# A change to a kernel

A Trainium2 kernel in Tile. Each change is traced through the code before it is run; then its result is given, and at the end why.

## The inputs

From the reference program:

~~~python
D_MODEL = 1024
BATCH = 1
SEQ = 512
DEPTH = 1
PLE_DIM = 256
CONV_WIDTH = 1024
CONV_K = 3
N_HEADS = 4
QK_DIM = 1024
V_DIM = 2048
DK = QK_DIM // N_HEADS
DV = V_DIM // N_HEADS
CHUNK = 64
EPS = 1e-6
SPLIT_SIZES = (CONV_WIDTH, CONV_WIDTH, CONV_WIDTH, CONV_WIDTH,
               QK_DIM, QK_DIM, V_DIM, V_DIM, V_DIM, N_HEADS, N_HEADS,
               D_MODEL, D_MODEL)
N_IN = sum(SPLIT_SIZES)
SPLIT_POINTS = tuple(int(s) for s in np.cumsum(SPLIT_SIZES)[:-1])
kernel_name = "hybrid_shortconv_mlstm_gated_merge"
_drawn_inputs = setup_inputs
def setup_inputs(seed: int = 0) -> dict:
    key = jax.random.key(seed)
    ks = jax.random.split(key, 16)
    nrm = jax.random.normal
    f32 = jnp.float32
    x = nrm(ks[0], (BATCH, SEQ, D_MODEL), f32)
    p = nrm(ks[1], (DEPTH, BATCH, SEQ, PLE_DIM), f32)
    g_mix = 1.0 + 0.02 * nrm(ks[2], (DEPTH, D_MODEL), f32)
    w_in = nrm(ks[3], (DEPTH, D_MODEL, N_IN), f32) * D_MODEL ** -0.5
    conv_w = nrm(ks[4], (DEPTH, CONV_K, CONV_WIDTH), f32) * CONV_K ** -0.5
    conv_b = 0.02 * nrm(ks[5], (DEPTH, CONV_WIDTH), f32)
    w_a_out = nrm(ks[6], (DEPTH, CONV_WIDTH, D_MODEL), f32) * CONV_WIDTH ** -0.5
    gb_noise = 0.1 * nrm(ks[7], (DEPTH, 2 * N_HEADS), f32)
    f_offset = jnp.concatenate([jnp.zeros((N_HEADS,), f32), jnp.linspace(3.0, 6.0, N_HEADS, dtype=f32)])
    b_gates = gb_noise + f_offset
    g_head = 1.0 + 0.02 * nrm(ks[8], (DEPTH, V_DIM), f32)
    w_b_out = nrm(ks[9], (DEPTH, V_DIM, D_MODEL), f32) * V_DIM ** -0.5
    w_o = nrm(ks[10], (DEPTH, D_MODEL, D_MODEL), f32) * D_MODEL ** -0.5
    g_ple = 1.0 + 0.02 * nrm(ks[11], (DEPTH, D_MODEL), f32)
    w_ple_gate = nrm(ks[12], (DEPTH, D_MODEL, D_MODEL), f32) * D_MODEL ** -0.5
    w_ple = nrm(ks[13], (DEPTH, PLE_DIM, D_MODEL), f32) * PLE_DIM ** -0.5
    g_final = 1.0 + 0.02 * nrm(ks[14], (D_MODEL,), f32)
    return {"x": x, "p": p, "g_mix": g_mix, "w_in": w_in, "conv_w": conv_w,
            "conv_b": conv_b, "w_a_out": w_a_out, "b_gates": b_gates,
            "g_head": g_head, "w_b_out": w_b_out, "w_o": w_o, "g_ple": g_ple,
            "w_ple_gate": w_ple_gate, "w_ple": w_ple, "g_final": g_final}
def setup_inputs(seed=0):
    import zlib
    import numpy as np
    out = dict(_drawn_inputs(seed))
    spreads = {}
    factors = {'g_mix': 4.185,
     'conv_b': 44.696,
     'g_head': 64.0,
     'g_ple': 64.0,
     'g_final': 8.251,
     'p': 8.0,
     'w_ple_gate': 8.0,
     'w_ple': 8.0}
    for name, (base, spread) in spreads.items():
        noise = np.random.default_rng([zlib.crc32(name.encode()), seed]).standard_normal(out[name].shape)
        drawn = base * np.exp(spread * noise) if base else spread * noise
        out[name] = __import__('jax').numpy.asarray(drawn.astype(out[name].dtype))
    for name, factor in factors.items():
        out[name] = (out[name] * factor).astype(out[name].dtype)
    return out
~~~

## The kernel

This version passes the check below. Parts that the changes do not touch are left out, as marked.

~~~python
from collections import deque
from contextlib import ExitStack
import concourse.bass as bass
import concourse.tile as tile
from concourse import mybir
from concourse.masks import make_identity
from concourse._compat import with_exitstack
F32 = mybir.dt.float32
F32R = mybir.dt.float32r
AF = mybir.ActivationFunctionType
ALU = mybir.AluOpType
P = 128
S = 512
NT = S // P
D = 1024
KT = D // P
PLE = 256
NH = 4
# ... lines 19 to 25 left out
HC = 4
HH = HC // 2
CW = 512
NRAW = 4
@with_exitstack
def hybrid_block(ctx, tc, x, p, g_mix, w_in, conv_w, conv_b, w_a_out, b_gates, g_head,
# ... lines 32 to 36 left out
    const = ctx.enter_context(tc.tile_pool(name="const", bufs=1))
    wraw = ctx.enter_context(tc.tile_pool(name="wraw", bufs=NRAW))
    wsplit = ctx.enter_context(tc.tile_pool(name="wsplit", bufs=2))
    ps_mm = ctx.enter_context(tc.tile_pool(name="ps_mm", bufs=4, space=bass.MemoryType.PSUM))
    ps_x = ctx.enter_context(tc.tile_pool(name="ps_x", bufs=4, space=bass.MemoryType.PSUM))
    dram = ctx.enter_context(tc.tile_pool(name="dram", bufs=1, space=bass.MemoryType.DRAM))
    def open_pool(name, bufs=1, **kw):
        c = tc.tile_pool(name=name, bufs=bufs, reuse_waits="tile", **kw)
        return c, c.__enter__()
    def close(*cs):
        for c in cs:
            c.__exit__(None, None, None)
    w_in_v = w_in[0].rearrange("(kt p) n -> p kt n", p=P)
    w_a_v = w_a_out[0].rearrange("(kt p) n -> p kt n", p=P)
    w_b_v = w_b_out[0].rearrange("(kt p) n -> p kt n", p=P)
    w_o_v = w_o[0].rearrange("(kt p) n -> p kt n", p=P)
    w_pg_v = w_ple_gate[0].rearrange("(kt p) n -> p kt n", p=P)
    w_ple_v = w_ple[0].rearrange("(kt p) n -> p kt n", p=P)
    chunks, operands = [], []
    H2 = S // 2
    def chunk(view, k0, pieces):
        got, pos = [], 0
        for c, n in pieces:
            got.append((view[:, k0:k0 + HC, c:c + n], slice(0, HC), slice(pos, pos + n)))
            pos += n
        chunks.append(got)
        return len(chunks) - 1
    def block(view, pieces, halves=(0, HC)):
        for k0 in halves:
            operands.append((chunk(view, k0, pieces), []))
    def pair(view, p1, p2, on_dve=0):
        where = ((p1, 0), (p2, 0), (p1, HC), (p2, HC)) if on_dve == 2 else ((p1, 0), (p1, HC), (p2, 0), (p2, HC))
        b11, b21, b12, b22 = (chunk(view, k, p) for p, k in where)
        if on_dve == 2:
            b12, b21 = b21, b12
        e2, e3 = (dve if on_dve >= n else None for n in (2, 1))
        t3 = [(b12, b22, e3)]
        operands.extend([(b11, [(b11, b12, e2)]), (b21, [] if e3 else t3), (b11, [(b11, b22, e2)]),
                         (b22, t3 if e3 else []), (b11, [(b11, b21, None)]), (b12, []), (b11, [])])
    chunks.append([(w_ple_v[:, k:k + 1, n * CW:(n + 1) * CW], slice(2 * n + k, 2 * n + k + 1), slice(0, CW))
                   for n in range(2) for k in range(2)])
    operands.append((0, []))
    qk_block = lambda h: block(w_in_v, [(Q + h * DK, DK), (K + h * DK, DK)])
    qk_block(1)
    qk_block(0)
    for h in range(NH):
        pair(w_in_v, [(V + h * DV, DV)], [(O + h * DV, DV)])
        if h % 2 == 0:
            pair(w_in_v, [(ZB + h * DV, DV)], [(ZB + (h + 1) * DV, DV)])
            pair(w_in_v, [((GB, GA)[h // 2], CW)], [((GB, GA)[h // 2] + CW, CW)], 2)
        elif h == 1:
            pair(w_in_v, *([(Q + i * DK, DK), (K + i * DK, DK)] for i in (2, 3)), 1)
    for c in range(0, KT * P, 2 * P):
        pair(w_in_v, *([(o + c, 2 * P) for o in os] for os in ((XA, CA), (BA, ZA))), 1)
    for n in range(2):
        block(w_a_v, [(n * CW, CW)])
    b11, b21, b22, b12 = ([chunk(w_b_v, (2 * g + r) * HC, [(n * CW, CW)]) for g in range(2)]
# ... lines 94 to 107 stand in the diff
        for to, c, eng in add:
            last_use[to] = i
            if eng is not None:
                last_use[c] = i
    state = {"raw": 0, "split": 0, "use": 0}
    raws, splits, pieces, active, fresh = {}, {}, deque(), [], []
    def load_raw(between=None):
        i = state["raw"]
        state["raw"] += 1
        raws[i] = spare[i] if i in spare else wraw.tile([P, HC, CW], F32, name=f"wraw{i}", tag="wraw")
        for src, ks, cs in chunks[i]:
# ... lines 119 to 124 stand in the diff
            if (spare[i] is None) if i in spare else (sum(c not in spare for c in raws) >= NRAW):
                break
            load_raw()
    def split_tiles(i, h):
        parts = [wsplit.tile([P, HH, CW], F32R, name=f"w{u}{i}{h}", tag=f"w{u}{h}", align_bytes=256)
                 for u in ("hi", "lo")]
        splits.setdefault(i, []).append(parts)
        return raws[operands[i][0]][:, HH * h:HH * h + HH, :], *parts
# ... lines 133 to 145 stand in the diff
        for c in [c for c in raws if last_use[c] == i]:
            del raws[c]
        load_free()
    def queue_split():
        i = state["split"]
        if i < len(operands):
            state["split"] = i + 1
            pieces.extend((i, h) for h in range(2))
    def next_operand(follow=True):
        i = state["use"]
        state["use"] += 1
        while pieces:
            split_half(*pieces.popleft())
        if follow:
            queue_split()
        got = splits.pop(i)
        return [[got[kt // HH][u][:, kt % HH, :] for kt in range(HC)] for u in range(2)]
    def tick():
# ... lines 164 to 167 left out
        active[:] = [g for g in active if not next(g, True)] + new
    def step(*some):
        tick()
        fresh.extend(g for g in some if g is not None)
    def drain():
        while active or fresh:
            tick()
    def mm3(ps, a, b, first, last, **kw):
        pe.matmul(ps, lhsT=a[0], rhs=b[0], start=first, stop=False, **kw)
        pe.matmul(ps, lhsT=a[0], rhs=b[1], start=False, stop=False, **kw)
        pe.matmul(ps, lhsT=a[1], rhs=b[0], start=False, stop=last, **kw)
    def cut(hi, lo, src, scale=None):
        if scale is None:
            act.activation(hi, src, AF.Copy)
            dve.tensor_tensor(lo, src, hi.bitcast(F32), ALU.subtract)
        else:
            act.activation(hi, src, AF.Copy, scale=scale)
            dve.scalar_tensor_tensor(lo, src, scale, hi.bitcast(F32), ALU.mult, ALU.subtract)
    def newton(e, a, r):
        dve.tensor_tensor(e, a, r, ALU.mult)
        dve.tensor_tensor(e, e, r, ALU.mult)
        dve.tensor_scalar(e, e, -0.5, 1.5, ALU.mult, ALU.add)
    ident = const.tile([P, P], F32, name="ident")
    make_identity(nc, ident)
# ... lines 192 to 199 left out
    nmr = const.tile([64, S], F32R, name="nmr", align_bytes=256)
    pool.memset(nmr.bitcast(F32), 0.0)
    sel = const.tile([64, NH, P], F32R, name="sel", align_bytes=256)
    pool.memset(sel.bitcast(F32), 0.0)
    ple_d = dram.tile([P, NT, D], F32, name="ple_d")
    yt_d = [dram.tile([P, 2, HC, H2], F32, name=f"yt_d{h}") for h in range(NH)]
    qk_d = {h: dram.tile([P, 4, S], F32, name=f"qk_d{h}") for h in (1, 3)}
    sg_d = [dram.tile([P, NT, CW], F32, name=f"sg_d{g}") for g in range(4)]
    z_d = {h: dram.tile([P, NT, DV], F32, name=f"z_d{h}") for h in (1, 3)}
    hn_ctx, hnp = open_pool("hn", side="right")
    hn_hi = hnp.tile([P, KT, S], F32R, name="hn_hi", align_bytes=256)
    hn_lo = hnp.tile([P, KT, S], F32R, name="hn_lo", align_bytes=256)
    hn = (hn_hi, hn_lo)
    hs_ctx, hsp = open_pool("hs", side="right")
    hs = {i: [hsp.tile([P, HC, H2], F32R, name=f"hs{i}{u}", align_bytes=256) for u in range(2)] for i in (1, 0, 3, 2)}
    tp_ctx, tp = open_pool("temps")
    def temp(tag, name=None, dt=F32):
        return tp.tile([P, S], dt, name=name or tag, tag=tag, bufs={"c": 3}.get(tag, 2))
    order = ["ma", "mb"]
    def bank(m, tag=None):
        return ps_mm.tile([P, S], F32, name="mm", tag=tag or order[m // 2], bufs=2)
    def block_fm(post=None):
        pss = [None] * 4
        for c in range(2):
            w = next_operand()
            for m in range(4):
                if c == 0:
                    pss[m] = bank(m)
                for kt in range(HC):
                    mm3(pss[m], [u[kt][:, m * P:(m + 1) * P] for u in w], [u[:, c * HC + kt, :] for u in hn],
                        c == 0 and kt == 0, c == 1 and kt == HC - 1)
                step(post(m, pss[m]) if c == 1 else None)
    def block_tm(lhs, post):
        pss = [None] * NT
        for c, (parts, k0) in enumerate(lhs):
            w = next_operand()
            for t in range(NT):
                if c == 0:
                    pss[t] = bank(t)
                for kt in range(HC):
                    mm3(pss[t], [u[:, k0 + kt, t * P:(t + 1) * P] for u in parts], [u[kt] for u in w],
                        c == 0 and kt == 0, c == len(lhs) - 1 and kt == HC - 1)
                step(post(t, pss[t]) if c == len(lhs) - 1 else None)
    def strassen(lhs, sink, fm=False, groups=1, place=None):
        acc, bb, cc, sn, sv = ([None, None] for _ in range(5))
        def product(j, banks, tag, task):
            for g in range(groups):
                w = next_operand()
                x = lhs[j * groups + g]
                for i in range(2):
                    if tag and g == 0:
                        banks[i] = bank(i, tag)
                    for f in (range(2) if fm else (0,)):
                        for kt in range(HC):
                            if fm:
                                f0 = (2 * i + f) * P
                                o, a, b = banks[i][:, f * H2:(f + 1) * H2], [u[kt][:, f0:f0 + P] for u in w], [u[:, kt, :] for u in x]
                            else:
                                o, a, b = banks[i], [u[:, kt, i * P:(i + 1) * P] for u in x], [u[kt] for u in w]
                            mm3(o, a, b, bool(tag) and g == 0 and kt == 0 and f == 0, g == groups - 1 and kt == HC - 1,
                                skip_group_check=not tag or f > 0)
                    step(task(i) if g == groups - 1 else None)
        def snap(to, i, tag, src, scale):
            to[i] = temp(tag)
            act.activation(to[i], src, AF.Copy, scale=scale)
        def out(u, v, op, n, t):
            c = place(n, t) if place else temp("c")
            dve.tensor_tensor(c, u, v, op)
            return c
        def t1(i):
            snap(sn, i, "s", acc[i], 1.0)
            yield
        def t2(i):
            c = out(sn[i], bb[i], ALU.add, 0, i)
            yield
            yield from sink(0, i, c)
        def t3(i):
            snap(sv, i, "v", cc[i], 1.0)
            yield
        def t5(i):
            snap(sn, i, "s", acc[i], -1.0)
            c = out(sn[i], cc[i], ALU.subtract, 1, i)
            yield
            yield from sink(1, i, c)
        def t6(i):
            snap(sn, i, "s", acc[i], -1.0)
            c = out(sn[i], sv[i], ALU.subtract, 1, 2 + i)
            yield
            yield from sink(1, 2 + i, c)
        a, b = order
        product(0, acc, a, t1)
        product(1, bb, b, t2)
        product(2, cc, b, t3)
        product(3, cc, None, lambda i: None)
        product(4, acc, None, t5)
        product(5, acc, None, t6)
        product(6, acc, None, lambda i: sink(0, 2 + i, acc[i]))
        order.reverse()
    def sink_conv(c, u, v, ya, ct):
        w = [[cw[:, j * KT + c + f:j * KT + c + f + 1] for j in range(3)] for f in range(2)]
        b = [cb[:, c + f:c + f + 1] for f in range(2)]
        part = [slice(f * H2, (f + 1) * H2) for f in range(2)]
        held = {}
        def taps(f):
            to = v[:, part[f]]
            dve.tensor_scalar(to, u[:, f, 2:], w[f][2], None, ALU.mult)
            for j in range(2):
                dve.scalar_tensor_tensor(to, u[:, f, j:j + H2], w[f][j], to, ALU.mult, ALU.add)
        def put(src, h):
            if not ya:
                ya.extend(hp.tile([P, KT, S], F32R, name=f"ya{i}", tag=t, align_bytes=256) for i, t in enumerate(("qk", "vv")))
            to = [t[:, c:c + 2, h * H2:(h + 1) * H2] for t in ya]
            src = src.rearrange("p (f s) -> p f s", f=2)
            act.activation(to[0], src, AF.Copy)
            yield
            dve.tensor_tensor(to[1], src, to[0].bitcast(F32), ALU.subtract)
# ... lines 316 to 326 left out
        def second(i, src):
            if i == 0:
                for f in range(2):
                    dve.scalar_tensor_tensor(v[:, part[f]], v[:, part[f]], b[f], src[:, part[f]], ALU.add, ALU.mult)
                return
            z = temp("e", "cz")
# ... lines 333 to 337 left out
            yield from put(v, 0)
        def third(i, src):
# ... lines 340 to 342 left out
            z = temp("e", "cz")
# ... lines 344 to 348 left out
        def fourth(i, src):
            if i == 0:
                held["x"] = ct[1]
                act.activation(held["x"], src, AF.Copy)
                yield
                return
            dve.tensor_copy(u[:, :, :2], u[:, :, H2:])
# ... lines 356 to 361 left out
            for f in range(2):
                dve.scalar_tensor_tensor(g[:, part[f]], v[:, part[f]], b[f], g[:, part[f]], ALU.add, ALU.mult)
            yield
            yield from put(g, 1)
        def sink(n, t, src):
            yield from ((first, fourth), (second, third))[n][t // 2](t % 2, src)
        return sink
    start_ctx, sp = open_pool("start")
    pin = sp.tile([P, NT, PLE], F32, name="pin", tag="hsf0", align_bytes=256)
    p_v = p[0, 0].rearrange("(t p) c -> p t c", p=P)
    for i, queue in enumerate((nc.sync, nc.scalar)):
        queue.dma_start(pin[:, 2 * i:2 * i + 2, :], p_v[:, 2 * i:2 * i + 2, :])
    state["raw"] = 1
    raws[0] = wraw.tile([P, HC, CW], F32, name="wraw0", tag="wraw")
    def load_ple(n):
        for src, ks, cs in chunks[0][2 * n:2 * n + 2]:
            nc.sync.dma_start(raws[0][:, ks, cs], src)
    load_ple(0)
    dve.memset(hn_lo[:, 0, :].bitcast(F32), 0.0)
    warm = bank(2)
    def keep_warm(n):
        for _ in range(n):
            pe.matmul(warm, lhsT=hn_lo[:, 0, :P], rhs=hn_lo[:, 0, :], start=True, stop=True)
    keep_warm(6)
    pT = [sp.tile([P, 2, S], F32R, name=f"pT{i}", tag="pT" if i else "hsf1", align_bytes=256) for i in range(2)]
    wg = sp.tile([P, KT, P], F32R, name="wg", align_bytes=256)
    prow = sp.tile([64, P], F32, name="prow")
    wg_raw = sp.tile([P, KT, 2 * NH], F32, name="wg_raw")
    bg = sp.tile([NH, 2], F32, name="bg")
    ss = sp.tile([P, NT], F32, name="ss")
    tmp = [sp.tile([P, NT], F32, name=f"rtmp{i}") for i in range(3)]
    ples = [temp(u, f"ple{i}") for i, u in enumerate("cccessvv")]
    xin = sp.tile([P, NT, D], F32, name="xin", tag="xin")
    hnf = sp.tile([P, KT, S], F32, name="hnf")
    sq = hnf[:, 0:2, :].rearrange("p k s -> p (k s)")
# ... lines 397 to 408 left out
    nc.gpsimd.dma_start(wg_raw, w_in_v[:, :, IG:IG + 2 * NH])
# ... lines 410 to 415 left out
    gp = prm[:, 56:64]
    pool.memset(wg.bitcast(F32), 0.0)
    def turn_p(k):
        pt = bank(k)
# ... lines 420 to 432 left out
    def turn_x(k):
        pt = ps_x.tile([P, S], F32, name="pt", tag="x")
# ... lines 435 to 439 left out
    def keep_ple(t, n, ps, on_dve=False):
# ... lines 441 to 447 left out
    def split_quarter(q, e_lo):
        hi, lo = (u[:, q % HH, :] for u in splits[0][q // HH])
# ... lines 450 to 452 left out
    def quarter(q):
        hi, lo = (u[:, q % HH, :] for u in splits[0][q // HH])
# ... lines 455 to 459 left out
    hi, lo, raw = quarter(0)
# ... lines 461 to 477 left out
    pss = [ps_x.tile([P, S], F32, name="mmp", tag="x") for t in range(NT)]
# ... lines 479 to 486 left out
    for hi, lo, raw in quarters:
# ... lines 488 to 499 left out
    pss = [bank(t) for t in range(NT)]
    for k, t in [(0, 0), (0, 1), (0, 2), (0, 3), (1, 0), (1, 1), (1, 2)]:
        ple_part(pss[t], 1, k, t)
    pt = ps_x.tile([P, S], F32, name="pt", tag="x")
# ... lines 504 to 516 left out
        src = wg_raw[:, :, g * NH:(g + 1) * NH]
# ... lines 518 to 526 left out
    pss = [bank(m) for m in range(4)]
# ... lines 528 to 541 left out
    def left():
# ... lines 543 to 553 left out
        for i, src, scale in ((0, hsf[0], 1.0), (3, a12, 1.0), (1, hsf[1], -1.0), (2, a21, 1.0)):
# ... lines 555 to 562 left out
    def keep_qk(m, ps, wait=None):
        u = temp("eevv"[m], "qk_s")
        act.activation(u, ps, AF.Copy)
        if wait is None:
            nc.gpsimd.dma_start(qk_d[1][:, m, :], u)
        else:
            wait.append(u)
        yield
    rows = sp.tile([NH, 8, S], F32, name="rows", tag="xin")
    li, lf, la, u1, off, bcf, ul0f, mxf = (rows[:, i, :] for i in range(8))
# ... lines 573 to 578 left out
        for g, dst in enumerate((li, lf)):
            act.activation(dst, psg[64 + 32 * g:64 + 32 * g + NH, :], AF.Identity, bias=bg[:, g:g + 1])
        yield
        for g, dst in enumerate((li, lf)):
# ... lines 583 to 585 left out
        act.activation(la, la, AF.Exp, scale=-1.0)
# ... lines 587 to 635 left out
        for kt in range(HC):
# ... lines 637 to 639 left out
    def sink_gate(g):
        def sink(n, t, src):
# ... lines 642 to 650 left out
    POFF = [0, 512, 896, 1152]
# ... lines 652 to 655 left out
    def turn(h, y):
        yc = hp.tile([P, 2, 2, HC, H2], F32, name="yc", tag="vv", align_bytes=256)[:, 0]
        pts = {}
        for i in range(3):
            for v in range(2 * i - 2, 2 * i) if i else ():
                act.activation(yc[:, :, v, :], pts[v].rearrange("p (h s) -> p h s", h=2), AF.Copy,
                               scale=gh[:, 4 * h + v:4 * h + v + 1])
            for v in range(2 * i, 2 * i + 2) if i < 2 else ():
                pts[v] = ps_x.tile([P, S], F32, name="pty", tag="x")
# ... lines 665 to 670 left out
        both = hp.tile([P, 2, 4, S], F32R, name="qk", tag="qk", align_bytes=256)
        return [both[:, i] for i in range(2)]
    def recut(h, qk):
        for _ in range(7):
# ... lines 675 to 686 left out
    def scores(h, qk, pr, pp, done):
# ... lines 688 to 706 left out
        for k in range(NT + 3):
# ... lines 708 to 718 left out
            sl = {j: slice(POFF[j], POFF[j] + S - T0[j]) for j in range(k - 3, k) if 0 <= j < NT}
            if k - 2 in sl:
                act.activation(pr[0][:, sl[k - 2]], pp[:, sl[k - 2]], AF.Copy)
            if k - 3 in sl:
                dve.tensor_tensor(pr[1][:, sl[k - 3]], pp[:, sl[k - 3]], pr[0][:, sl[k - 3]].bitcast(F32), ALU.subtract)
            if k - 1 in sl:
                j = k - 1
                dve.scalar_tensor_tensor(pp[:, sl[j]], sc[j][:, T0[j]:], DK ** -0.5, e[j][:, T0[j]:], ALU.mult, ALU.mult)
            if k - 3 in sl and k - 3 > 0:
                pool.tensor_tensor(pp[:, T0[k - 3]:S], pp[:, T0[k - 3]:S], pp[:, sl[k - 3]], ALU.add)
# ... lines 729 to 731 left out
    def head(h, qk):
        vv = []
        def sink_qk(n, t, src):
            fs, ps = slice(2 * (t % 2), 2 * (t % 2) + 2), slice(t // 2 * H2, (t // 2 + 1) * H2)
            src = src.rearrange("p (f s) -> p f s", f=2)
            if n == 1:
                nc.gpsimd.dma_start(qk_d[h + 1][:, fs, ps], src)
                return
            if not qk:
                qk.extend(qk_tile())
            cut(*[u[:, fs, ps] for u in qk], src)
            yield
        if h == 2:
            strassen(hn_lhs, sink_qk, True)
        pr = [hq2.tile([P, 1280], F32R, name=f"pr{i}", align_bytes=256) for i in range(2)]
        pp = hq2.tile([P, 1280], F32, name="pp")
        gt = []
        def sink_vo(n, t, src):
            if n == 0:
                if not vv:
                    both = hp.tile([P, 2, NT, DV], F32R, name="vv", tag="vv", align_bytes=256)
                    vv.extend(both[:, i] for i in range(2))
                act.activation(vv[0][:, t, :], src, AF.Copy)
                if t < 2:
                    yield
                dve.tensor_tensor(vv[1][:, t, :], src, vv[0][:, t, :].bitcast(F32), ALU.subtract)
            elif h % 2:
                so = temp("e", "so")
# ... lines 760 to 764 left out
        def scored():
            both = hp.tile([P, 2, NT, DV], F32, name="gty", tag="qk", align_bytes=256)
            gt.extend(both[:, i] for i in range(2))
            if h % 2:
                nc.gpsimd.dma_start(gt[0], z_d[h])
        active.append(scores(h, qk, pr, pp, scored))
        strassen(hn_lhs, sink_vo)
# ... lines 772 to 779 left out
        def weighted_sum(t, ps):
            dve.tensor_scalar(y[:, t, :], ps, inv[:, t:t + 1], None, ALU.mult)
            junk = temp("e", "junk")
            act.activation(junk, y[:, t, :], AF.Square, accum_out=hss[:, t:t + 1])
            yield
        late = []
        for t in range(NT):
            ps = ps_x.tile([P, S], F32, name="pv", tag="x")
            for j in range(t + 1):
                mm3(ps, [ptile(u, j, t) for u in pr], [u[:, j, :] for u in vv], j == 0, j == t)
            if t == 1:
                psd = ps_x.tile([P, S], F32, name="psd", tag="x")
                for i in range(NT):
                    pe.matmul(psd[:, i:i + 1], lhsT=pp[:, i * P:(i + 1) * P], rhs=ones, start=True, stop=True)
            late.append(weighted_sum(t, ps))
            if t == 0:
                step()
            else:
                step(*([denominators(psd)] if t == 1 else []), *late)
# ... lines 799 to 801 left out
        def rsqrt():
            a, r, e = htmp
            dve.tensor_scalar(a, hss, 1.0 / DV, EPS, ALU.mult, ALU.add)
# ... lines 805 to 812 left out
        def sink_z(n, t, src):
            sz = temp("e", "sz")
# ... lines 815 to 825 left out
        active.append(rsqrt())
        if h % 2 == 0:
            strassen(hn_lhs, sink_z)
        return y
    def finish(h, y, wait):
        for _ in range(wait):
            yield
        yield from turn(h, y)
    hp_ctx, hp = open_pool("heads")
    hq_ctx, hq2 = open_pool("scores")
    qks = [qk_tile()] + [[] for _ in range(3)]
    for h in range(NH):
        y = head(h, qks[h])
        active.append(finish(h, y, 2 + h % 2))
        if h % 2 == 0:
            active.append(recut(h + 1, qks[h + 1]))
            strassen(hn_lhs, sink_gate(h))
    close(hq_ctx)
    ya = []
    mp_ctx, mp = open_pool("merge")
    m = mp.tile([P, NT, D], F32, name="m", tag="m")
    cv_ctx, cvp = open_pool("conv")
    cu = cvp.tile([P, 2, H2 + 2], F32, name="cu")
    cv = cvp.tile([P, S], F32, name="cv")
    ct = [m[:, 2 + i, CW:] for i in range(2)]
# ... lines 851 to 858 stand in the diff
    hsf = [hsf[:, g] for g in range(2)]
    units = {}
    def left_high(k):
        j, g = divmod(k, 2)
        a11, a21, a12, a22 = (yf[2 * g + r][:, v] for r, v in ((0, 0), (0, 1), (1, 0), (1, 1)))
        src = (a11, a12, hsf[g], a12, a11, a21, a22)[j]
        both = wbp.tile([P, 2, HC, H2], F32R, name=f"l{k}", tag=f"ring{k % 3}", align_bytes=256)
        units[k] = [both[:, u] for u in range(2)]
        scale = -1.0 if j == 4 else 1.0
        act.activation(units[k][0], src, AF.Copy, scale=scale)
        return lambda: dve.scalar_tensor_tensor(both[:, 1], src, scale, both[:, 0].bitcast(F32), ALU.mult, ALU.subtract)
    def left_first():
        for _ in range(5):
            yield
        for k in range(3):
            low = left_high(k)
            yield
            low()
            yield
        for g in range(2):
            (a11, a21), (a12, a22) = ([yf[2 * g + r][:, v] for v in range(2)] for r in range(2))
            dve.tensor_tensor(hsf[g], a22, a21, ALU.subtract)
            yield
            dve.tensor_tensor(a21, a11, a21, ALU.subtract)
            yield
            dve.tensor_tensor(a11, hsf[g], a11, ALU.add)
            yield
            if g == 0:
                dve.tensor_tensor(a12, a11, a12, ALU.subtract)
                yield
    def left_heads():
        yield
        for k in range(3, 14):
            yield
# ... lines 893 to 898 stand in the diff
            if k == 3:
                yield
                dve.tensor_tensor(yf[3][:, 0], yf[2][:, 0], yf[3][:, 0], ALU.subtract)
    sgb = deque()
    todo = deque((n, t) for n, ts in ((0, (0, 1)), (1, range(NT)), (0, (2, 3))) for t in ts)
    def load_gate(to):
        if todo:
            n, t = todo.popleft()
            nc.gpsimd.dma_start(to, sg_d[n][:, t, :])
            sgb.append(to)
    def gate_conv(n):
        sga = [temp(u, "sga") for u in "sscc"]
        for t in range(NT):
            nc.sync.dma_start(sga[t], sg_d[2 + n][:, t, :])
        def post(t, ps):
            dve.tensor_tensor(m[:, t, n * CW:(n + 1) * CW], sga[t], ps, ALU.mult)
            yield
        return post
    active.append(left_first())
    block_tm([(ya, 0), (ya, HC)], gate_conv(0))
    close(cv_ctx)
    sg_ctx, sgp = open_pool("gates")
# ... lines 921 to 938 stand in the diff
        dve.tensor_tensor(sg, sg, src, ALU.mult)
        dve.tensor_tensor(mc, mc, sg, ALU.add)
# ... lines 941 to 1014 stand in the diff
        dve.tensor_tensor(etot, ess[:, :, 0], ess[:, :, 1], ALU.add)
        dve.tensor_scalar(a, etot, 1.0 / D, EPS, ALU.mult, ALU.add)
        pool.tensor_tensor(r, a, mhalf, ALU.pow)
        yield
        newton(e, a, r)
# ... lines 1020 to 1040 stand in the diff
        for c in cs:
# ... lines 1042 to 1049 stand in the diff
        a, r, _ = (u[:, t:t + 1] for u in etmp)
        dve.tensor_scalar(a, fss[:, t, i:i + 1], 1.0 / D, base[:, t:t + 1], ALU.mult, ALU.add)
        pool.tensor_tensor(r, a, mhalf[:, :1], ALU.pow)
    def final_scale(t):
        a, r, e = (u[:, t:t + 1] for u in etmp)
        dve.scalar_tensor_tensor(e, r, a, r, ALU.mult, ALU.mult)
        dve.tensor_scalar(e, e, -0.5, 1.5, ALU.mult, ALU.add)
        dve.tensor_tensor(fs[:, t:t + 1], r, e, ALU.mult)
    def final(t, n, on_act=False):
# ... lines 1059 to 1065 stand in the diff
            dve.tensor_scalar(y, xg[:, t, :], f, None, ALU.mult)
        (nc.scalar if on_act else nc.sync).dma_start(out[0, t * P:(t + 1) * P, half[n]], y)
    pss = [bank(t) for t in range(NT)]
    for t in range(2):
        last_part(t, [0], 0, CW, pss[t])
    drain()
    for t in range(3):
        last_part(t, [1] if t < 2 else [0, 1], 0, CW, pss[t])
    psl = ps_x.tile([P, S], F32, name="mml", tag="x")
    last_part(3, [0, 1], 0, CW // 2, pss[3])
    last_part(3, [0, 1], CW // 2, CW, psl)
    dve.tensor_scalar(base, fss[:, :, 0], 1.0 / D, EPS, ALU.mult, ALU.add)
    q = [slice(CW, CW + CW // 2), slice(CW + CW // 2, D)]
    gated(pss[0], 0, half[1])
    squares(0, half[1], 1)
    power(0, 1)
    gated(pss[1], 1, half[1])
    squares(1, half[1], 1)
# ... lines 1084 to 1086 left out
        final(0, n)
    final_scale(1)
    for n in range(2):
        final(1, n)
    gated(pss[2], 2, half[1])
    squares(2, half[1], 1)
    power(2, 1)
    gated(pss[3][:, :CW // 2], 3, q[0])
    squares(3, q[0], 1)
    final_scale(2)
    final(2, 1)
    gated(psl[:, :CW // 2], 3, q[1])
    final(2, 0, True)
    squares(3, q[1], 2)
    dve.tensor_scalar(base[:, 3:4], fss[:, 3, 1:2], 1.0 / D, base[:, 3:4], ALU.mult, ALU.add)
    power(3, 2)
# ... lines 1103 to 1109 stand in the diff
    import numpy as np
    import concourse.bacc as bacc
    from concourse.bass_utils import run_bass_kernel_spmd as run
    nc = bacc.Bacc("TRN2", target_bir_lowering=False, num_devices=1)
    arrays, args = {}, []
    for name in _INS:
        a = np.ascontiguousarray(inputs[name])
        arrays[f"in_{name}"] = a
        args.append(nc.dram_tensor(f"in_{name}", a.shape, mybir.dt.from_np(a.dtype), kind="ExternalInput").ap())
    args.append(nc.dram_tensor("out_0", (1, S, D), F32, kind="ExternalOutput").ap())
    with tile.TileContext(nc) as tc:
        hybrid_block(tc, *args)
    r = run(nc, [arrays], core_ids=[0])
    return r.results[0]["out_0"]
~~~

## The check

Each version is built for the chip and then run in the instruction-level simulator with its race detector on. The run must end, and the outputs must be finite and agree with the reference within bounds. A version can fail by a data race, a semaphore race, a deadlock, NaN or inf, wrong values, a read of memory that it has not written, or a refusal by the build. The simulator fills memory that was never written with NaN and refuses most reads of bytes that still belong to an earlier tile. Tile gives a tile its slot at its first write; tiles of one tag take their slots in the order in which the code first writes them, while other ready work may be reordered; a deadlock over slots is found when the kernel is built. The race detector takes semaphore waits and drains, with what follows from them, as order. Queue order serves between TensorE's matmuls and transposes, except in the row-tile case below; on another engine it does not order a compute instruction's write after an earlier compute instruction's read, whatever the distance. It also counts as data races, when nothing orders them, two engines on one PSUM bank and 32-partition quadrant, reads included; two matmuls from different row tiles of one tiling mode into one bank and quadrant; and two Pool instructions in which different Q7 cores both read or both write the same 16 partitions, the cores being counted from each operand's start partition. A wait on an engine's compute instruction covers its earlier compute instructions. Most reads of SBUF or PSUM bytes last written under another tensor's name are refused, padding included.

## Change 1, to the kernel above

~~~diff
--- before.py
+++ after.py
@@ -94,14 +94,19 @@
                           for r, n in ((0, 0), (1, 0), (1, 1), (0, 1)))
     spare = {b12[0]: None}
     adds = {0: [(b11, b12, 0, None)], 1: [(b11, b12, 1, None)], 4: [(b11, b22, 0, None)], 5: [(b11, b22, 1, None)],
-            7: [(b12, b22, 0, dve)], 8: [(b11, b21, 0, None)], 9: [(b12, b22, 1, dve), (b11, b21, 1, None)]}
+            7: [(b12, b22, 0, pool)], 8: [(b11, b21, 0, None)], 9: [(b11, b21, 1, None), (b12, b22, 1, pool)]}
     for j, u in enumerate((b11, b21, b11, b22, b11, b12, b11)):
         for g in range(2):
             operands.append((u[g], [(to[i], c[i], e) for to, c, i, e in adds.get(2 * j + g, ())]))
     place_b12 = b12[0]
-    for view in (w_o_v, w_pg_v):
-        for n in range(2):
-            block(view, [(n * CW, CW)], (HC, 0) if view is w_o_v and n == 0 else (0, HC))
+    o11, sums, o21, o22, o12 = (chunk(w_o_v, k, [(n * CW, CW)]) for k, n in ((HC, 0), (HC, 0), (0, 0), (0, 1), (HC, 1)))
+    begun = {sums: o12}
+    first_o = len(operands)
+    operands.extend([(o11, []), (sums, [(sums, o22, None)]), (o21, [(o12, o22, None)]), (sums, [(sums, o21, None)]),
+                     (o22, []), (o12, []), (sums, [])])
+    low_on_pool = {(first_o + i, 1) for i in (4, 5)}
+    for n in range(2):
+        block(w_pg_v, [(n * CW, CW)])
     last_use = {}
     for i, (r, add) in enumerate(operands):
         last_use[r] = i
@@ -119,6 +124,16 @@
             nc.sync.dma_start(raws[i][:, ks, cs], src)
             if between:
                 between = between()
+        if i in begun:
+            active.append(begin_sum(i))
+    def add_chunk(to, c, ks):
+        for src, _, cs in chunks[c]:
+            nc.gpsimd.dma_start(raws[to][:, ks, cs], src[:, ks, :], accum_op=ALU.add)
+    def begin_sum(i):
+        yield
+        yield
+        for h in range(2):
+            add_chunk(i, begun[i], slice(HH * h, HH * h + HH))
     def load_free():
         while state["raw"] < len(chunks):
             i = state["raw"]
@@ -133,13 +148,14 @@
     def split_half(i, h, e_lo=None):
         t, hi, lo = split_tiles(i, h)
         act.activation(hi, t, AF.Copy)
-        (e_lo or dve).tensor_tensor(lo, t, hi.bitcast(F32), ALU.subtract)
+        eng = e_lo or (pool if (i, h) in low_on_pool else dve)
+        eng.tensor_tensor(lo, t, hi.bitcast(F32), ALU.subtract)
         ks = slice(HH * h, HH * h + HH)
         for to, c, eng in operands[i][1]:
             if eng is not None:
                 eng.tensor_tensor(raws[to][:, ks, :], raws[to][:, ks, :], raws[c][:, ks, :], ALU.add)
-            for src, _, cs in chunks[c] if eng is None else ():
-                nc.gpsimd.dma_start(raws[to][:, ks, cs], src[:, ks, :], accum_op=ALU.add)
+            else:
+                add_chunk(to, c, ks)
         if h == 1:
             done(i)
     def done(i):
@@ -851,8 +867,9 @@
     for c in range(0, KT, 2):
         strassen(hn_lhs, sink_conv(c, cu, cv, ya, ct), True)
     close(hs_ctx, hn_ctx)
+    yf_ctx, yfp = open_pool("yf", side="right")
     wb_ctx, wbp = open_pool("wb", side="right")
-    yf = [wbp.tile([P, 2, HC, H2], F32, name=f"yf{h}") for h in range(NH)]
+    yf = {h: (wbp if h % 2 else yfp).tile([P, 2, HC, H2], F32, name=f"yf{h}", tag=f"yf{h}", align_bytes=256) for h in (0, 2, 1, 3)}
     for h in (0, 2, 1, 3):
         nc.gpsimd.dma_start(yf[h], yt_d[h])
     hsf = wbp.tile([P, 2, HC, H2], F32, name="yhs", tag="yhs", align_bytes=256)
@@ -893,6 +910,7 @@
             low = left_high(k)
             yield
             low()
+            made.append(k)
             if k == 5:
                 spare[place_b12] = wbp.tile([P, HC, CW], F32, name="wraws", tag="yhs", align_bytes=256)
                 load_free()
@@ -921,18 +939,64 @@
     for i in range(4):
         load_gate(temp("e", "sgb") if i > 1 else sgp.tile([P, S], F32, name=f"sgx{i}"))
     block_tm([(ya, 0), (ya, HC)], gate_conv(1))
-    mg = [hp.tile([P, KT, S], F32R, name=f"mg{i}", tag=t, align_bytes=256) for i, t in enumerate(("qk", "vv"))]
-    def turn_half(dst, src, n, h):
-        ss = slice(h * H2, (h + 1) * H2)
+    la, lb = (hp.tile([P, 2, 2, HC, H2], F32R, name=f"l{u}", tag=t, align_bytes=256) for u, t in (("a", "qk"), ("b", "vv")))
+    o_a11, o_s1, o_s2, o_a12 = ([u[:, i, v] for v in range(2)] for u in (la, lb) for i in range(2))
+    o_a22 = []
+    f21, f1 = (yf[0][:, v] for v in range(2))
+    f11 = []
+    def quarter_turned(h, n):
         pts = [ps_x.tile([P, S], F32, name="pth", tag="x") for _ in range(2)]
-        k0 = n * HC
         for i in range(HC):
             for t in range(2):
+                k = n * HC + i
                 pe.transpose(pts[i // 2][:, (i % 2) * H2 + t * P:(i % 2) * H2 + (t + 1) * P],
-                             src[:, 2 * h + t, (k0 + i) * P:(k0 + i + 1) * P], ident)
-        yield
-        for i in range(2):
-            cut(*[u[:, k0 + 2 * i:k0 + 2 * i + 2, ss] for u in dst], pts[i].rearrange("p (f s) -> p f s", f=2))
+                             m[:, 2 * h + t, k * P:(k + 1) * P], ident)
+        return [(slice(2 * i, 2 * i + 2), pts[i].rearrange("p (f s) -> p f s", f=2)) for i in range(2)]
+    def cut_quarter(to, q):
+        for ks, pt in q:
+            cut(*[u[:, ks, :] for u in to], pt)
+    made = []
+    def lefts_1():
+        assert len(made) == 14 or max(made) >= 11
+        q = quarter_turned(0, 1)
+        yield
+        for ks, pt in q:
+            act.activation(f21[:, ks, :], pt, AF.Copy)
+        q = quarter_turned(0, 0)
+        yield
+        for ks, pt in q:
+            dve.tensor_tensor(f1[:, ks, :], pt, f21[:, ks, :], ALU.subtract)
+        u = yfp.tile([P, 2, HC, H2], F32R, name="lc", tag="yf2", align_bytes=256)
+        o_a22.extend(u[:, v] for v in range(2))
+        cut_quarter(o_a22, q)
+        yield
+        cut(*o_s1, f1)
+    def lefts_2():
+        q = quarter_turned(1, 1)
+        yield
+        cut_quarter(o_a11, q)
+        for ks, pt in q:
+            f11.append((ks, temp("c", "f11")))
+            act.activation(f11[-1][1].rearrange("p (f s) -> p f s", f=2), pt, AF.Copy)
+    def lefts_3():
+        for ks, f in f11:
+            dve.tensor_tensor(f1[:, ks, :], f1[:, ks, :], f.rearrange("p (f s) -> p f s", f=2), ALU.add)
+        act.activation(o_s2[0], f1, AF.Copy, scale=-1.0)
+        yield
+        dve.scalar_tensor_tensor(o_s2[1], f1, -1.0, o_s2[0].bitcast(F32), ALU.mult, ALU.subtract)
+        q = quarter_turned(1, 0)
+        yield
+        cut_quarter(o_a12, q)
+        for ks, f in f11:
+            pool.tensor_tensor(f21[:, ks, :], f.rearrange("p (f s) -> p f s", f=2), f21[:, ks, :], ALU.subtract)
+        yield
+        for ks, pt in q:
+            dve.tensor_tensor(f1[:, ks, :], f1[:, ks, :], pt, ALU.subtract)
+        yield
+        cut(*o_s4, f1)
+        yield
+        act.activation(o_s3[0], f21, AF.Copy)
+        pool.tensor_tensor(o_s3[1], f21, o_s3[0].bitcast(F32), ALU.subtract)
     def sink_heads(n, t, src):
         sg = sgb.popleft()
         mc = m[:, t, n * CW:(n + 1) * CW]
@@ -941,74 +1005,85 @@
         yield
         yield
         load_gate(sg)
-        if t % 2:
-            yield from turn_half(mg, m, n, t // 2)
+        if n == 1 and t % 2:
+            yield from (lefts_1, lefts_2)[t // 2]()
     active.append(left_heads())
     strassen(units, sink_heads, groups=2)
     close(wb_ctx, sg_ctx)
-    def turn_to(dst, src, n, scale):
-        ks = range(n * HC, (n + 1) * HC)
-        yield
-        pts = {}
-        for i in range(3):
-            if i > 0:
-                for k in ks[2 * i - 2:2 * i]:
-                    cut(dst[0][:, k, :], dst[1][:, k, :], pts[k], scale[:, k:k + 1])
-            for k in ks[2 * i:2 * i + 2]:
-                pts[k] = ps_x.tile([P, S], F32, name="ptk", tag="x")
-                for t in range(NT):
-                    pe.transpose(pts[k][:, t * P:(t + 1) * P], src[:, t, k * P:(k + 1) * P], ident)
-            yield
     ep_ctx, ep = open_pool("end")
-    h2_ctx, h2p = open_pool("h2", side="right")
-    h2 = [h2p.tile([P, KT, S], F32R, name=f"h2_{i}", align_bytes=256) for i in range(2)]
+    wo_ctx, wop = open_pool("wo", side="right")
+    ls = wop.tile([P, 2, 2, HC, H2], F32R, name="ls", align_bytes=256)
+    o_s4, o_s3 = ([ls[:, i, v] for v in range(2)] for i in range(2))
     xr = ep.tile([P, NT, D], F32, name="xr")
+    xs = [xr[:, (t + 2) % NT, :] for t in range(NT)]
     gfin = ep.tile([P, D], F32, name="gfin")
-    ple = ep.tile([P, NT, D], F32, name="ple")
     ess = ep.tile([P, NT, 2], F32, name="ess")
     etot = ep.tile([P, NT], F32, name="etot")
     er = ep.tile([P, NT], F32, name="er")
     etmp = [ep.tile([P, NT], F32, name=f"etmp{i}") for i in range(3)]
     half = [slice(0, CW), slice(CW, D)]
+    ple = []
     def load_end():
-        for n in range(2):
-            for t in range(NT):
-                nc.gpsimd.dma_start(xr[:, t, half[n]], x[0, t * P:(t + 1) * P, half[n]])
-                if t % 2:
-                    yield
+        for n, h in ((0, 1), (1, 0), (1, 1), (0, 0)):
+            for t in range(2 * h, 2 * h + 2):
+                nc.gpsimd.dma_start(xs[t][:, half[n]], x[0, t * P:(t + 1) * P, half[n]])
+            yield
+        yield
+        u = mp.tile([P, NT, D], F32, name="ple", tag="m")
         for t in range(NT):
-            yield
-            nc.gpsimd.dma_start(ple[:, t, :], ple_d[:, t, :])
+            nc.gpsimd.dma_start(u[:, t, :], ple_d[:, t, :])
+            ple.append(u[:, t, :])
+            yield
         nc.gpsimd.dma_start(gfin, g_final.partition_broadcast(P))
-    def add_residual(n):
-        def post(t, ps):
-            sl = xr[:, t, half[n]]
-            dve.tensor_tensor(sl, sl, ps, ALU.add)
-            sq = temp("c", "esq")
-            act.activation(sq, sl, AF.Square, accum_out=ess[:, t, n:n + 1])
-            yield
-        return post
+    h2 = {}
+    def turn_to(h, n):
+        if h not in h2:
+            u = hp.tile([P, 2, KT, H2], F32R, name="h2", tag=("vv", "qk")[h], align_bytes=256)
+            h2[h] = [u[:, v] for v in range(2)]
+        pts = [ps_x.tile([P, S], F32, name="ptk", tag="x") for _ in range(2)]
+        at = [pts[i % 2][:, i // 2 * H2:(i // 2 + 1) * H2] for i in range(HC)]
+        for i in range(HC):
+            for t in range(2):
+                k = n * HC + i
+                pe.transpose(at[i][:, t * P:(t + 1) * P], xs[2 * h + t][:, k * P:(k + 1) * P], ident)
+        yield
+        for i in range(HC):
+            k = n * HC + i
+            cut(h2[h][0][:, k, :], h2[h][1][:, k, :], at[i], gp[:, k:k + 1])
     ends = load_end()
     next(ends)
     active.append(ends)
-    post = add_residual(0)
-    pss = [None] * NT
-    w = {}
-    for c, ts in ((1, (0, 1)), (0, (0, 1)), (1, (2, 3)), (0, (2, 3))):
-        if c not in w:
-            w[c] = next_operand(len(w) == 0)
-        for t in ts:
-            if c == 1:
-                pss[t] = bank(t)
+    active.append(lefts_3())
+    acc, bb, cc = ([None, None] for _ in range(3))
+    def add_residual(row, n, op, src, last):
+        def post(i):
+            t = 2 * (2 - row) + i
+            sl = xs[t][:, half[n]]
+            dve.tensor_tensor(sl, sl, src[i], op)
+            if last:
+                sq = temp("c", "esq")
+                act.activation(sq, sl, AF.Square, accum_out=ess[:, t, n:n + 1])
+            yield
+            if last and i == 1:
+                yield from turn_to(2 - row, n)
+        return post
+    for left, banks, tag, row, n, op, last in (
+            (o_a11, acc, order[0], 1, 0, ALU.add, False),
+            (o_s1, cc, order[1], 2, 1, ALU.subtract, False),
+            (o_a12, bb, "x", 1, 0, ALU.add, True),
+            (o_s2, acc, None, 1, 1, ALU.subtract, False),
+            (o_s4, cc, None, 1, 1, ALU.subtract, True),
+            (o_s3, acc, None, 2, 1, ALU.subtract, True),
+            (o_a22, acc, None, 2, 0, ALU.add, True)):
+        w = next_operand()
+        post = add_residual(row, n, op, banks, last)
+        for i in range(2):
+            if tag:
+                banks[i] = ps_x.tile([P, S], F32, name="mmb", tag="x") if tag == "x" else bank(i, tag)
             for kt in range(HC):
-                mm3(pss[t], [u[:, c * HC + kt, t * P:(t + 1) * P] for u in mg], [u[kt] for u in w[c]],
-                    c == 1 and kt == 0, c == 0 and kt == HC - 1)
-            if (c, t) == (1, 3):
-                queue_split()
-            step(post(t, pss[t]) if c == 0 else None)
-    active.append(turn_to(h2, xr, 0, gp))
-    block_tm([(mg, 0), (mg, HC)], add_residual(1))
-    active.append(turn_to(h2, xr, 1, gp))
+                mm3(banks[i], [u[:, kt, i * P:(i + 1) * P] for u in left], [u[kt] for u in w],
+                    bool(tag) and kt == 0, kt == HC - 1, skip_group_check=not tag)
+            step(post(i))
     def norm_scale():
         yield
         a, r, e = etmp
@@ -1020,21 +1095,36 @@
         dve.tensor_tensor(er, r, e, ALU.mult)
     active.append(norm_scale())
     fss = ep.tile([P, NT, 4], F32, name="fss")
-    xg = mp.tile([P, NT, D], F32, name="xg", tag="m")[:, :, half[0]]
+    xg = ep.tile([P, NT, CW], F32, name="xg")
     def gated(ps, t, c):
-        sl = xr[:, t, c]
+        sl = xs[t][:, c]
         g = temp("e")[:, :c.stop - c.start]
         act.activation(g, ps, AF.Sigmoid, scale=er[:, t:t + 1])
-        dve.tensor_tensor(g, g, ple[:, t, c], ALU.mult)
+        dve.tensor_tensor(g, g, ple[t][:, c], ALU.mult)
         dve.tensor_tensor(sl, sl, g, ALU.add)
     def squares(t, c, i):
-        act.activation(temp("c")[:, :c.stop - c.start], xr[:, t, c], AF.Square, accum_out=fss[:, t, i:i + 1])
+        act.activation(temp("c")[:, :c.stop - c.start], xs[t][:, c], AF.Square, accum_out=fss[:, t, i:i + 1])
     def gate_embedding(t, ps):
         gated(ps, t, half[0])
         yield
         squares(t, half[0], 0)
-        pool.tensor_tensor(xg[:, t, :], xr[:, t, half[0]], gfin[:, half[0]], ALU.mult)
-    block_tm([(h2, 0), (h2, HC)], gate_embedding)
+        pool.tensor_tensor(xg[:, t, :], xs[t][:, half[0]], gfin[:, half[0]], ALU.mult)
+    def lhs_x(t, k):
+        return [u[:, k, t % 2 * P:(t % 2 + 1) * P] for u in h2[t // 2]]
+    pss = [None] * NT
+    w = {}
+    for c, ts in ((0, (2, 3)), (1, (2, 3)), (1, (0, 1)), (0, (0, 1))):
+        if c not in w:
+            w[c] = next_operand(len(w) == 0)
+        begin = pss[ts[0]] is None
+        for t in ts:
+            if begin:
+                pss[t] = bank(t)
+            for kt in range(HC):
+                mm3(pss[t], lhs_x(t, c * HC + kt), [u[kt] for u in w[c]], begin and kt == 0, not begin and kt == HC - 1)
+            if (c, t) == (1, 1):
+                queue_split()
+            step(None if begin else gate_embedding(t, pss[t]))
     base = ep.tile([P, NT], F32, name="base")
     wl = []
     def last_part(t, cs, a, b, ps):
@@ -1042,8 +1132,7 @@
             if c == len(wl):
                 wl.append(next_operand())
             for kt in range(HC):
-                mm3(ps[:, :b - a], [u[:, c * HC + kt, t * P:(t + 1) * P] for u in h2],
-                    [u[kt][:, a:b] for u in wl[c]], c == 0 and kt == 0, c == 1 and kt == HC - 1)
+                mm3(ps[:, :b - a], lhs_x(t, c * HC + kt), [u[kt][:, a:b] for u in wl[c]], c == 0 and kt == 0, c == 1 and kt == HC - 1)
             tick()
     fs = ep.tile([P, NT], F32, name="fs")
     def power(t, i):
@@ -1059,7 +1148,7 @@
         y = temp("sv"[n], "y")
         f = fs[:, t:t + 1]
         if n:
-            dve.scalar_tensor_tensor(y, xr[:, t, half[1]], f, gfin[:, half[1]], ALU.mult, ALU.mult)
+            dve.scalar_tensor_tensor(y, xs[t][:, half[1]], f, gfin[:, half[1]], ALU.mult, ALU.mult)
         elif on_act:
             act.activation(y, xg[:, t, :], AF.Copy, scale=f)
         else:
@@ -1103,7 +1192,7 @@
     final_scale(3)
     final(3, 0, True)
     final(3, 1)
-    close(ep_ctx, mp_ctx, hp_ctx, tp_ctx, h2_ctx)
+    close(ep_ctx, mp_ctx, hp_ctx, tp_ctx, wo_ctx, yf_ctx)
 _INS = ["x", "p", "g_mix", "w_in", "conv_w", "conv_b", "w_a_out", "b_gates", "g_head",
         "w_b_out", "w_o", "g_ple", "w_ple_gate", "w_ple", "g_final"]
 def kernel(**inputs):
~~~

### Trace

1. The diff in order.
- b adds: `b12 += b22` moves from DVE to `pool`; the pair at 9 is reordered.
- w_o: four blocks become seven operands over chunks `o11, sums, o21, o22, o12`; `begun` starts a sum; `low_on_pool` moves two low halves.
- `load_raw` appends `begin_sum`; `add_chunk` holds the accumulating DMA.
- `yf` is split over pools `yfp` and `wbp`; `made` records finished units.
- `mg` becomes `la` (tag qk) and `lb` (tag vv); `lefts_1/2/3` fill the left operands.
- The w_o product becomes a seven-product loop; `ls`, `xs`, `ple`, `h2` and `xg` move.
- The w_pg first half runs in the order (0, 2-3), (1, 2-3), (1, 0-1), (0, 0-1); closes change.

2. Do the weights carry the right sums? `begun` makes sums = b11+b12. The split of operand 1 then adds b22, and operand 3 adds b21. So operands 1, 3 and 6 see b11+b12, then +b22, then +b21. Operand 2 makes o12 = b12+b22 before operand 5. Each add listed in `operands` follows the split read of the same half, and `accum_op` is issued from GpSimd, which the Trainium skill's DMA page requires. Closed.

3. Does the algebra hold? Row 1 is h=1, column 1 is k half 1. C12 = -(a11·b11 + s2·S2) - (s1·S1 + s4·b22) needs s1+s2 = -a11 and s2+s4 = -a12. C22 needs s3 = a11-a21 and s2+s3 = -a22. The code: `f1` = a22-a21 = s1; adding f11 and negating gives s2 = -(a22-a21+a11); `f21` = a11-a21 = s3; `f1` minus a12 is s4. C21: b11 gives a11+s2+a22 = a21, b21 gives a22, b12 and b22 give 0. Algebra correct.

4. Are the raw chunks resident in time? With NRAW 4: b22[1] frees at split 9 and lets o11 in; b12[1] at 11 lets sums in; b11[0] at 12 lets o21 in; b11[1] at 13 lets o22 in; o11's split lets o12 in. `begin_sum` emits its DMAs on its third resume; sums is split during use first_o, later than that. o12 exists when operand 2 adds to it. An append to `active` made inside the comprehension is still iterated. Closed.

5. `yf` reuse. `left_high(k)` has j, g = divmod(k, 2). yf[0] is last read at k=10 and yf[2] at k=11. `left_heads` resumes: yield; yield; high 3; low 3 and an extra yield; then high k at tick 2k-2 and low k at 2k-1. `lefts_1` starts at tick 24 (t5(1) is queued at tick 20, its resumes are 21 to 24), when made holds 12. The assert passes and f21, f1 and `lc` overwrite only finished halves.

6. How ticks advance generators. Lines 164 to 167 of `tick` are left out. `strassen` itself shows that a fresh generator is resumed in the next tick: t5(0) must snap acc[0] before product 5 adds to it, and only one tick, that of i=1, lies between. The printed line `active[:] = [g for g in active if not next(g, True)] + new` resumes each active one once per tick.

7. When is `o_a11` written? It is `la[:, 0, :]`, and `cut_quarter(o_a11, q)` in `lefts_2` writes it. `lefts_2` runs from `sink_heads` for n=1, t=3, that is from t6(1), queued by the last step of product 5. With groups=2, `step(task(i) if g == groups - 1 else None)` stands inside the i loop, so product 6 gives 4 ticks, (g,i) = (0,0), (0,1), (1,0), (1,1). Resumes of t6(1):
- 1, at (0,0): `snap`, `out`, first yield.
- 2, at (0,1): the sink's multiply and add into m, yield.
- 3, at (1,0): second yield.
- 4, at (1,1): `load_gate(sg)`, then `quarter_turned(1, 1)` issues the transposes, yield.
- 5: the cut of a11 and the two `f11` copies.
Product 6 ends after resume 4.

8. Does anything tick between product 6 and the first reader? `close(wb_ctx, sg_ctx)` does not. `next(ends)` resumes only `load_end`. `active.append(lefts_3())` only appends. `next_operand()` calls `split_half` and `queue_split`, not `tick`. The loop's first tuple is `(o_a11, acc, order[0], 1, 0, ALU.add, False)`; for i=0 it issues four `mm3` with lhsT `u[:, kt, 0:128]` of o_a11's high and low, and only then `step(post(i))`. That step's tick is resume 5. So twelve matmuls read la[:, 0, 0:2, kt, 0:128] before any instruction that writes it has been created.

9. Could those bytes be written under la by someone else? la is first written at tick 27 by `cut(*o_s1, f1)`, which covers la[:, 1] only. la[:, 0] is written by `cut_quarter(o_a11, q)` alone. The slot of tag qk last held `ya0` of the conv branch. Dependencies are recorded from program order, so the later cut becomes a write after the read, not a producer. The first i=0 product therefore meets bytes that belong to an earlier tile.

10. Are the other left operands late too? `o_s1` is written at tick 27, ahead of product 2. `lefts_3` runs in loop ticks 1 to 6: `f11` is filled in tick 1 by t6(1), which stands before lefts_3 in `active`. The low of s2 comes at tick 2, a12 at tick 3, s4 at tick 5, s3 at tick 6. Their readers start after ticks 4 (a12), 6 (s2), 8 (s4) and 10 (s3). Quarter (1,0) is transposed at loop tick 2, after sink(0,3) added at tick 1. Only a11 for i=0 is early; i=1 follows the cut.

11. Operands and banks. GpSimd computes only on SBUF tiles, among them raws, splits, f21, temps and ls; `pt` is read by ACT and DVE. The order of acc reads and later adds follows step 6: the post of product 6 for i=1 is resumed before product 7 adds to acc[1]. The cross-product accumulation has start false after the first product, so no bits of a full bank are cleared. Closed.

12. Weighing. Weights, algebra and the remaining timings hold. The fault of steps 7 to 9 is fixed in program order on every schedule: the first w_o product reads the a11 operand one tick before it is cut, from a slot holding another tile's data. The forecast is a refused read; the left-out tick lines are the only reservation.

Verdict before the run: it reads memory that it has not written, or goes out of bounds (chance of passing: 19 in 100).

### Result

The version read memory that it had not written, or went out of bounds.

~~~text
RuntimeError: Attempt to read data for sbuf tensor la_6497 (id: 841) accessed memory that's potentially conflicting with
  - ya0_4722 (line 326, id: 654)
~~~

## Trying a fix

Steps 7 to 9 found it: `la_6497` is the tensor read, and `ya0_4722`, named with line 326, still owns the qk slot's bytes. The repair can supply the missing fifth resume of t6(1), which runs the cut in `lefts_2`, before product 1; one tick after the merge Strassen does so.

~~~diff
--- before.py
+++ after.py
@@ -1010,4 +1010,5 @@
     active.append(left_heads())
     strassen(units, sink_heads, groups=2)
+    tick()
     close(wb_ctx, sg_ctx)
     ep_ctx, ep = open_pool("end")
~~~

The added tick cuts a11 and fills `f11` before any w_o matmul. `load_end` and `lefts_3` join afterwards, so their loop ticks stay as traced; sink(0, 3) merely adds into `m` one tick earlier. Two `c` temps of three stay held, with no new claimant before loop tick 3. Any pending weight piece likely was already split. The residual risk is a later fault in the untested w_o, `h2` or gate code that the refused read hid. Chance of passing: 77 in 100.

The patched version passed the check.

The run confirms that the added `tick()` closes the refused read and that no later fault in the w_o, `h2` or gate code shows in the simulator; the patched version was not run on a chip. The patch cures the fault, because the cut of a11 is now created before its first reader. It gives up the w_o matmuls that stood in program order between the fourth and fifth resumes. That pending weight pieces were already split rests on left-out lines.

## Why change 1 failed

A read takes its producer from program order, so a generator must have created the write before the reading matmul is created. No wait can supply a write that comes later in the program.

Before the change the first w_o products read rows 0 and 1 of `mg` in k half 1. `turn_half` for n=1, t=1 had cut them well before. Rows 2 and 3, cut from n=1, t=3, were read only after four steps of the w_o loop. The change made those late rows the first left operand.

A chip would be harmed: by the code nothing writes a11 into those bytes before the matmuls, so stale data would enter the sums.

The trace in hindsight. The forecast was right. Steps 7 to 9 decided it and hold: five resumes against four ticks. The recount of the seven products and of the later operands' ticks agrees with the printed code. Step 6 rested on the left-out lines of `tick`, inferred from `t5(0)` having one tick before product 5; the results fit that. The patched version keeps the w_o loop and the place of `lefts_3` in it, so step 10's margins also held in its run.

To carry over. When a generator stepped by ticks produces the first operand of the next phase, count its resumes against the ticks left before the first reader, and check each half of a shared tile separately.
